# A change to a kernel

A Trainium2 kernel in Tile. Each change is traced through the code before it is run; then its result is given, and at the end why.

## The inputs

From the reference program:

~~~python
D_MODEL = 1024
BATCH = 1
SEQ = 2048
DEPTH = 1
MIX_WIDTH = D_MODEL
ATTN_WIDTH = MIX_WIDTH // 2
SSM_WIDTH = MIX_WIDTH - ATTN_WIDTH
HEAD_DIM = 64
N_Q_HEADS = ATTN_WIDTH // HEAD_DIM
N_KV_HEADS = 2
KV_GROUP = N_Q_HEADS // N_KV_HEADS
WINDOW = 128
BLOCK = 128
ROPE_THETA = 500000.0
ROT_DIM = HEAD_DIM // 4
SSM_GROUP_CH = 16
N_SSM_GROUPS = SSM_WIDTH // SSM_GROUP_CH
SSM_STATE = 64
DT_MIN = 0.001
DT_MAX = 0.1
D_FF = 128 * ((8 * D_MODEL // 3 + 127) // 128)
CONV_WIDTH = 3
NORM_EPS = 1e-5
Q_COLS = N_Q_HEADS * HEAD_DIM
KV_COLS = N_KV_HEADS * HEAD_DIM
IN_COLS = Q_COLS + 2 * KV_COLS + SSM_WIDTH
MASK_VALUE = -1e30
kernel_name = "hybrid_swa_sink_s5_convffn"
_first_inputs = setup_inputs
_narrow_inputs = setup_inputs
~~~

The reference program's inputs, by name, type and shape:

~~~text
x: float32 [1, 2048, 1024]
ln1_g: float32 [1, 1024]
w_in: float32 [1, 1024, 1280]
b_in: float32 [1, 1280]
sinks: float32 [1, 8]
lam_re: float32 [1, 32, 64]
lam_im: float32 [1, 32, 64]
log_step: float32 [1, 32]
ssm_b_re: float32 [1, 32, 64, 16]
ssm_b_im: float32 [1, 32, 64, 16]
ssm_c_re: float32 [1, 32, 16, 64]
ssm_c_im: float32 [1, 32, 16, 64]
ssm_d: float32 [1, 32, 16]
w_glu: float32 [1, 512, 512]
b_glu: float32 [1, 512]
g_attn: float32 [1, 512]
g_ssm: float32 [1, 512]
w_out: float32 [1, 1024, 1024]
ln2_g: float32 [1, 1024]
w_up: float32 [1, 1024, 5632]
conv_w: float32 [1, 3, 5632]
conv_b: float32 [1, 5632]
w_down: float32 [1, 2816, 1024]
lnf_g: float32 [1024]
~~~

## The kernel

This version passes the check below. Parts that the changes do not touch are left out, as marked.

~~~python
from contextlib import ExitStack
import numpy as np
import concourse.bass as bass
import concourse.tile as tile
from concourse import mybir
from concourse._compat import with_exitstack
F32 = mybir.dt.float32
F32R = mybir.dt.float32r
U32 = mybir.dt.uint32
AF = mybir.ActivationFunctionType
ALU = mybir.AluOpType
AX = mybir.AxisListType
P = 128
L = 2048
D = 1024
NB = L // P
KT = D // P
DH = 64
NH = 8
NKV = 2
QC, KC, SW = 512, 128, 512
G, PST, CH = 32, 64, 16
T = 8
NCH = L // T
DF = 2816
NF = DF // P
HT, HF = L // 2, L // 4
EPS = 1e-5
NEG = -1e30
C_IDN, C_MQ, C_MC, C_ONE = 0, 128, 256, 384
C_DM = C_ONE + 2
C_N = C_DM + CH
C_SH = C_N
C_ALL = C_SH + 1024
def constants():
# ... lines 36 to 47 left out
    inv = (500000.0 ** (-np.arange(8) * 2.0 / 16)).astype(np.float32)
    ang = np.arange(L, dtype=np.float32)[:, None] * inv[None]
    cos, sin = np.cos(ang.astype(np.float64)), np.sin(ang.astype(np.float64))
    rope = np.stack([np.concatenate([cos, cos], -1), np.concatenate([-sin, sin], -1)], 1)
    rope = rope.reshape(NB, P, 2, 16).transpose(1, 0, 2, 3)
    return c, np.ascontiguousarray(rope.astype(np.float32))
def f(ap):
    return ap.bitcast(F32)
@with_exitstack
def trunk(ctx, tc, a, out):
    nc = tc.nc
    V, S, Q, E, Y = nc.vector, nc.scalar, nc.gpsimd, nc.tensor, nc.sync
    PS = bass.MemoryType.PSUM
    DR = bass.MemoryType.DRAM
    def pool(stack, name, bufs=1, **kw):
        return stack.enter_context(tc.tile_pool(name=name, bufs=bufs, reuse_waits="tile", **kw))
    cst = pool(ctx, "cst", side="right")
    sm = pool(ctx, "sm", 4, side="right")
    dr = ctx.enter_context(tc.tile_pool(name="dr", bufs=1, space=DR))
    ps = pool(ctx, "ps", 1, space=PS)
    def bank(nm, shape):
        return ps.tile(shape, F32, name=nm, bufs=2 if nm in ("ps", "pz") else 1)
    cc = cst.tile([P, C_N], F32, name="cc")
    idn = cc[:, C_IDN:C_IDN + P]
    ones = cc[:, C_ONE:C_ONE + 2]
    mhalf = cst.tile([P, 4], F32, name="mhalf")
    Q.memset(mhalf, -0.5)
    cw = cst.tile([P, 6 * NF], F32, name="cw")
    cb = cst.tile([P, 2 * NF], F32, name="cb")
    rad = cst.tile([P, 2, G], F32, name="rad")
    GB = 2
    NJ = G // GB
    us_d = dr.tile([G * CH, T, NCH], F32, name="us_d")
    ys_d = dr.tile([G * CH, T, NCH], F32, name="ys_d")
    tb_d = dr.tile([NJ, P, 4, NCH], F32, name="tb_d")
    m_d = dr.tile([NJ, P, 2, 2, GB, P], F32, name="m_d")
    d_d = dr.tile([NJ // 2, P, 2, 2 * GB, P], F32, name="d_d")
    qk_d = dr.tile([NB, P, 24, DH], F32, name="qk_d")
    v_d = dr.tile([NB, P, 4, NKV, DH], F32, name="v_d")
    h_d = dr.tile([NB, P, D], F32, name="h_d")
    h2_d = dr.tile([4, P, KT, HF], F32, name="h2_d")
    act_d = dr.tile([NB // 2, P, NF, 2 * P], F32, name="act_d")
    def bcast(src, n):
        return src.rearrange("(o n) -> o n", o=1).broadcast_to([P, n])
    def ts_(o, i, s1, o0, s2=None, o1=None, eng=None):
        (eng or V).tensor_scalar(out=o, in0=i, scalar1=s1, scalar2=s2, op0=o0, **({} if o1 is None else {"op1": o1}))
    def tt_(o, x, y, op, eng=None):
        (eng or V).tensor_tensor(out=o, in0=x, in1=y, op=op)
    def stt_(o, x, s, y, o0, o1):
        V.scalar_tensor_tensor(out=o, in0=x, scalar=s, in1=y, op0=o0, op1=o1)
    def rstd_of(ss, n):
        s4 = sm.tile([P, 4], F32, name="rs")
        v, y, t, r = (s4[:, i:i + 1] for i in range(4))
        ts_(v, ss, 1.0 / n, ALU.mult, EPS, ALU.add)
        tt_(y, v, mhalf[:, 0:1], ALU.pow, Q)
        stt_(t, y, v, y, ALU.mult, ALU.mult)
        stt_(r, t, -3.0, y, ALU.add, ALU.mult)
        return r
    def split(hi, lo, x, eng=None):
        S.copy(out=hi, in_=x)
        tt_(lo, x, f(hi), ALU.subtract, eng)
    left, right = ExitStack(), ExitStack()
    wp = pool(right, "wp", side="right")
    xa = pool(right, "xa", 2, side="right")
    wus = ExitStack()
    wu = pool(wus, "wu", side="right")
    sp = pool(left, "sp")
    tps = ExitStack()
    tp = pool(tps, "tp")
    ln1 = sp.tile([P, KT], F32, name="ln1")
    b_u = sp.tile([P, 4], F32, name="b_u")
    w_h = {n: pl.tile([P, KT, w], F32R, name=f"w{n}_h") for n, w, pl in (("u", SW, wu), ("q", 768, wp))}
    w_l = {n: pl.tile([P, KT, w], F32R, name=f"w{n}_l") for n, w, pl in (("u", SW, wu), ("q", 768, wp))}
    b_qkv = wp.tile([P, 768], F32, name="b_qkv")
    rope = wp.tile([P, NB, 2, 16], F32, name="rope")
    x_ts = {}
    def load_x(b):
        x_t = xa.tile([P, D], F32, name="x_t")
        Y.dma_start(out=x_t, in_=a["x"][0, b * P:(b + 1) * P, :])
        x_ts[b] = x_t
    raws = [xa.tile([P, SW], F32, name="u_t", bufs=4) for _ in range(4)]
    t = xa.tile([P, 24 * DH], F32, name="qx", bufs=1)
    raws += [t[:, i * SW:(i + 1) * SW] for i in range(3)] + [xa.tile([P, SW], F32, name="vx", bufs=1)]
    def load_w(n, k):
        c0, w = (768, SW) if n == "u" else (0, 768)
        raw = raws.pop(0) if raws else xa.tile([P, w], F32, name="qf")
        Y.dma_start(out=raw, in_=a["w_in"][0, k * P:(k + 1) * P, c0:c0 + w])
        if n == "u" and k in (3, 5, 7):
            S.activation(out=raw, in_=raw, func=AF.Copy, scale=ln1[:, k:k + 1])
            Q.tensor_copy(out=w_h[n][:, k, :], in_=raw)
            tt_(w_l[n][:, k, :], raw, f(w_h[n][:, k, :]), ALU.subtract, Q)
            return
        S.activation(out=w_h[n][:, k, :], in_=raw, func=AF.Copy, scale=ln1[:, k:k + 1])
        stt_(w_l[n][:, k, :], raw, ln1[:, k:k + 1], f(w_h[n][:, k, :]), ALU.mult, ALU.subtract)
    load_x(0)
    Y.dma_start(out=cc, in_=a["consts"][:, 0:C_N])
    Y.dma_start(out=ln1, in_=a["ln1_g"][0].rearrange("(k p) -> p k", p=P))
    S.mul(out=ln1, in_=ln1, mul=-0.5)
    load_w("u", 0)
    load_x(1)
    for k in range(1, KT):
        load_w("u", k)
    Y.dma_start(out=b_u, in_=a["b_in"][0, 768:].rearrange("(k p) -> p k", p=P))
    u_t = None
    def norm_in(g):
        hi = xa.tile([P, KT, 2 * P], F32R, name="hnT_hi")
        lo = xa.tile([P, KT, 2 * P], F32R, name="hnT_lo")
        for b in (2 * g, 2 * g + 1):
            if b not in x_ts:
                load_x(b)
            x_t = x_ts.pop(b)
            hn = xa.tile([P, D], F32, name="hn", bufs=1)
            ss = sm.tile([P, 1], F32, name="ss")
            dump = hn if g else tp.tile([P, D], F32, name="cn")
            S.activation(out=dump, in_=x_t, func=AF.Square, accum_out=ss)
            r = rstd_of(ss, D)
            ts_(hn, x_t, r, ALU.mult)
            for hf in range(2):
                pt = bank(("pp", "px", "po", "ps")[(b * 2 + hf) % 4] if g == 0 else "pp", [P, 4, P])
                for j in range(4):
                    k = hf * 4 + j
                    E.transpose(out=pt[:, j, :], in_=hn[:, k * P:(k + 1) * P], identity=idn)
                ks = slice(hf * 4, hf * 4 + 4)
                ts = slice((b % 2) * P, (b % 2 + 1) * P)
                split(hi[:, ks, ts], lo[:, ks, ts], pt)
        return hi, lo
    def proj_u(g, hi, lo):
        nonlocal u_t
        for j in range(4):
            pu = bank("pz", [P, 2 * P])
            cs = slice(j * P, (j + 1) * P)
            n = 0
            for k in range(KT):
                for l, r in ((w_h, hi), (w_h, lo), (w_l, hi)):
                    E.matmul(out=pu, lhsT=l["u"][:, k, cs], rhs=r[:, k, :], start=n == 0, stop=n == 3 * KT - 1)
                    n += 1
            if g % 2 == 0 and j == 0:
                u_t = [xa.tile([P, T, 64], F32, name="u_t", bufs=4) for _ in range(4)]
            S.activation(out=u_t[j][:, :, (g % 2) * 32:(g % 2 + 1) * 32].rearrange("p t k -> p k t"),
                         in_=pu.rearrange("p (k t) -> p k t", t=T), func=AF.Identity, bias=b_u[:, j:j + 1])
            if g % 2 == 1:
                c0 = (g // 2) * 64
                Y.dma_start(out=us_d[j * P:(j + 1) * P, :, c0:c0 + 64], in_=u_t[j])
    vlast = {}
    def proj_qkv(b, hi, lo):
        en = V if b >= NB - 2 else Q
        ts = slice((b % 2) * P, (b % 2 + 1) * P)
        pq = bank("pi", [P, 512])
        pkv = bank("ps", [P, 256])
        n = 0
        for k in range(KT):
            for l, r in ((hi, w_h), (hi, w_l), (lo, w_h)):
                st, sp_ = n == 0, n == 3 * KT - 1
                E.matmul(out=pq, lhsT=l[:, k, ts], rhs=r["q"][:, k, 0:512], start=st, stop=sp_)
                E.matmul(out=pkv, lhsT=l[:, k, ts], rhs=r["q"][:, k, 512:768], start=st, stop=sp_)
                n += 1
        qf = xa.tile([P, 768], F32, name="qf")
        stt_(qf[:, 0:QC], pq, 0.125, b_qkv[:, 0:QC], ALU.mult, ALU.add)
        tt_(qf[:, QC:768], pkv, b_qkv[:, QC:768], ALU.add)
        x = qf[:, 0:640].rearrange("p (h d) -> p h d", d=DH)
        ra = xa.tile([P, 10, 16], F32, name="ra", bufs=1)
        rb = xa.tile([P, 10, 16], F32, name="rb", bufs=1)
        rc, rs = (rope[:, b, i, :].rearrange("p (o d) -> p o d", o=1).broadcast_to([P, 10, 16]) for i in range(2))
        tt_(ra, x[:, :, 0:16], rc, ALU.mult, en)
        tt_(rb[:, :, 0:8], x[:, :, 8:16], rs[:, :, 0:8], ALU.mult, en)
        tt_(rb[:, :, 8:16], x[:, :, 0:8], rs[:, :, 8:16], ALU.mult, en)
        tt_(x[:, :, 0:16], ra, rb, ALU.add, en)
        qx = xa.tile([P, 24, DH], F32R, name="qx", bufs=1)
        q2 = qx[:, 0:16].rearrange("p (h x) d -> p h x d", x=2)
        k4 = qx[:, 16:].rearrange("p (v x y) d -> p v x y d", x=2, y=2)
        split(q2[:, :, 0], q2[:, :, 1], x[:, 0:8])
        for y in range(2):
            split(k4[:, :, 0, y], k4[:, :, 1, y], x[:, 8:10], en)
        Y.dma_start(out=qk_d[b], in_=f(qx))
        v = qf[:, 640:768].rearrange("p (h d) -> p h d", d=DH)
        vx = xa.tile([P, 4, NKV, DH], F32R, name="vx", bufs=1)
        split(vx[:, 0], vx[:, 1], v, en)
        n = 2
        if b - 1 in vlast:
            dv = xa.tile([P, NKV, DH], F32, name="dv", bufs=1)
            tt_(dv, v, vlast.pop(b - 1), ALU.subtract, en)
            split(vx[:, 2], vx[:, 3], dv, en)
            n = 4
        Y.dma_start(out=v_d[b, :, 0:n], in_=f(vx[:, 0:n]))
        vlast[b] = v
    hnT = {}
    def pass_a(g):
        hnT[g] = norm_in(g)
        if 0 < g < NB // 2 - 1:
            both_qkv(g - 1)
        proj_u(g, *hnT[g])
    def both_qkv(g):
        for b in (2 * g, 2 * g + 1):
            proj_qkv(b, *hnT[g])
    aux = cst.tile([P, 20], F32, name="aux")
    sink, nsink, g_a = aux[:, 0:NH], aux[:, NH:2 * NH], aux[:, 16:20]
    snk = wp.tile([P, NH], F32, name="snk")
    Y.dma_start(out=snk, in_=bcast(a["sinks"][0], NH))
    Y.dma_start(out=g_a, in_=a["g_attn"][0].rearrange("(k p) -> p k", p=P))
    s5 = snk.rearrange("p (v i r) -> p v i r", v=NKV, r=2)
    for r in range(2):
        V.tensor_copy(out=sink.rearrange("p (v r i) -> p v r i", v=NKV, r=2)[:, :, r, :], in_=s5[:, :, :, r])
    ts_(nsink, sink, -1.0, ALU.mult)
    ts_(g_a, g_a, -0.5, ALU.mult)
    pass_a(0)
    for k in range(KT):
        load_w("q", k)
    Y.dma_start(out=b_qkv, in_=bcast(a["b_in"][0, 0:768], 768))
    Y.dma_start(out=rope, in_=a["rope"])
    ts_(b_qkv[:, 0:QC], b_qkv[:, 0:QC], 0.125, ALU.mult)
    pass_a(1)
    H0, H1 = slice(0, PST), slice(PST, P)
    shm = sp.tile([P, T, P], F32R, name="shm")
    for h in range(2):
        shf = tp.tile([P, T // 2, P], F32, name="shf")
        Y.dma_start(out=shf, in_=a["consts"][:, C_SH + h * 512:C_SH + (h + 1) * 512].rearrange("p (t m) -> p t m", m=P))
        S.copy(out=shm[:, h * 4:h * 4 + 4], in_=shf)
    lt = tp.tile([G, 2, 2, PST], F32, name="lt")
    for i, nm in enumerate(("lam_re", "lam_im")):
        for d in range(2):
            Y.dma_start(out=lt[:, i, d], in_=a[nm][0])
    dt = tp.tile([P, G], F32, name="dt")
    Y.dma_start(out=dt, in_=bcast(a["log_step"][0], G))
    bre = tp.tile([P, G, CH], F32, name="bre")
    bim = tp.tile([P, G, CH], F32, name="bim")
    for t_, nm in ((bre, "ssm_b_re"), (bim, "ssm_b_im")):
        for hs in (H0, H1):
            Y.dma_start(out=t_[hs], in_=a[nm][0].rearrange("g p c -> p g c"))
    cn = tp.tile([P, 4, 2, 2, PST], F32, name="cn")
    for i, nm in enumerate(("ssm_c_re", "ssm_c_im")):
        for d in range(2):
            Y.dma_start(out=cn[:, :, i, d, :],
                        in_=a[nm][0].rearrange("g c p -> (g c) p").rearrange("(j r) p -> r j p", r=P))
    dsk = sp.tile([P, G, CH], F32, name="dsk")
    Y.dma_start(out=dsk, in_=bcast(a["ssm_d"][0].rearrange("g c -> (g c)"), G * CH))
    m2 = cc[:, C_DM:C_DM + CH].rearrange("p (o c) -> p o c", o=1).broadcast_to([P, G, CH])
    tt_(dsk, dsk, m2, ALU.mult, Q)
    cr = tp.tile([6 * NF // 2, 3, P], F32, name="cr")
    Y.dma_start(out=cr[:, 0:2], in_=a["conv_w"][0].rearrange("t (s p) -> (t s) p", p=P).rearrange("(s r) p -> r s p", s=2))
    Y.dma_start(out=cr[0:2 * NF, 2], in_=a["conv_b"][0].rearrange("(f p) -> f p", p=P))
# ... lines 288 to 296 left out
    lam = tp.tile([P, 2, G], F32, name="lam")
    V.tensor_copy(out=lam, in_=pl)
    cT = sp.tile([P, 2, G * CH], F32, name="cT")
# ... lines 300 to 304 left out
    cS = sp.tile([P, G * CH], F32, name="cS")
# ... lines 306 to 308 left out
    ang = tp.tile([P, 2, G], F32, name="ang")
# ... lines 310 to 314 left out
    def tmp(n):
        return tp.tile([P, 2, G], F32, name="tr_" + n)
    MAGIC = 12582912.0
    nq, fl, red, z2, sn, cs_, od = (tmp(n) for n in ("nq", "fl", "red", "z2", "sn", "cs", "od"))
    ts_(nq, ang, float(2 / np.pi), ALU.mult, MAGIC, ALU.add)
    ts_(nq, nq, MAGIC, ALU.subtract)
    stt_(red, nq, -1.5703125, ang, ALU.mult, ALU.add)
    stt_(red, nq, -4.837512969970703125e-4, red, ALU.mult, ALU.add)
    stt_(red, nq, -7.54978995489188216e-8, red, ALU.mult, ALU.add)
    ts_(fl, nq, 0.25, ALU.mult, -0.375, ALU.add)
    ts_(fl, fl, MAGIC, ALU.add)
    ts_(fl, fl, MAGIC, ALU.subtract)
    stt_(nq, fl, -4.0, nq, ALU.mult, ALU.add)
    tt_(z2, red, red, ALU.mult)
# ... lines 329 to 357 left out
    pw = tp.tile([P, 2, G, T + 1], F32, name="pw")
# ... lines 359 to 362 left out
    pt1 = tp.tile([P, G, 4], F32, name="pt1")
    def cmul(ore, oim, xre, xim, yre, yim, t1, eng=None):
        tt_(ore, xre, yre, ALU.mult, eng)
        tt_(t1, xim, yim, ALU.mult, eng)
        tt_(ore, ore, t1, ALU.subtract, eng)
        tt_(oim, xre, yim, ALU.mult, eng)
        tt_(t1, xim, yre, ALU.mult, eng)
        tt_(oim, oim, t1, ALU.add, eng)
# ... lines 371 to 378 left out
    V.tensor_copy(out=xm[:, 1], in_=pw[:, 1, :, 1])
    tt_(den, lam, lam, ALU.mult)
    tt_(den[:, 0], den[:, 0], den[:, 1], ALU.add)
    V.reciprocal(out=den[:, 0], in_=den[:, 0])
# ... lines 383 to 387 left out
    tt_(den[:, 1], xm[:, 0], lam[:, 1], ALU.mult)
    tt_(fc[:, 1], fc[:, 1], den[:, 1], ALU.subtract)
    tt_(fc[:, 1], fc[:, 1], den[:, 0], ALU.mult)
    bb = sp.tile([P, 2, G, CH], F32, name="bb")
    bt = tp.tile([P, G, CH], F32, name="bt")
    fb = [fc[:, i].rearrange("p (g o) -> p g o", o=1).broadcast_to([P, G, CH]) for i in range(2)]
    cmul(bb[:, 0], bb[:, 1], bre, bim, fb[0], fb[1], bt, eng=Q)
    p1, p2, q1, q2 = (sp.tile([P, G, T], F32, name=n) for n in ("p1", "p2", "q1", "q2"))
# ... lines 396 to 405 left out
    ph = tp.tile([P, 8, 2, G], F32, name="ph")
    V.tensor_copy(out=ph[:, 0, 0], in_=cos_[:, 1])
    V.tensor_copy(out=ph[:, 0, 1], in_=sin_[:, 1])
    for j in range(7):
        sq2 = tmp("sin")
        tt_(sq2, ph[:, j], ph[:, j], ALU.mult)
        stt_(ph[:, j + 1, 1], ph[:, j, 0], 2.0, ph[:, j, 1], ALU.mult, ALU.mult)
        tt_(ph[:, j + 1, 0], sq2[:, 0], sq2[:, 1], ALU.subtract)
    NP = G // 2
    php = sp.tile([P, 8, 2, NP], F32, name="php")
    for i, hs in enumerate((H0, H1)):
        S.copy(out=php[hs].rearrange("p i x g -> p (i x) g"),
               in_=ph[hs].rearrange("p i x (g r) -> p (i x) g r", r=2)[:, :, :, i])
    nsn = sp.tile([P, 3, NP], F32, name="nsn")
    S.mul(out=nsn, in_=php[:, 5:8, 1], mul=-1.0)
    NT0 = 32
    tb0 = sp.tile([P, 2, NP, NT0], F32, name="tb0")
    tb1 = tp.tile([P, NP, NT0 // 2], F32, name="tb1")
# ... lines 424 to 432 left out
    def bc(x):
        return x.rearrange("p g (c o) -> p g c o", o=1).broadcast_to(sh4)
    def bt_(x):
        return x.rearrange("p g (o t) -> p g o t", o=1).broadcast_to(sh4)
    def tables(j):
        tb = mt.tile([P, 3, NCH], F32, name="tb", bufs=2)
        t2 = mt.tile([P, 2, NCH // 2], F32, name="tt2", bufs=2)
        S.copy(out=tb[:, 0:2, 0:NT0], in_=tb0[:, :, j, :])
        for i in range(5, 8):
            n = 1 << i
            lo, hi = slice(0, n), slice(n, 2 * n)
            c_, s_ = (php[:, i, x, j:j + 1] for x in range(2))
            S.mul(out=t2[:, 0, lo], in_=tb[:, 1, lo], mul=nsn[:, i - 5, j:j + 1])
            S.mul(out=t2[:, 1, lo], in_=tb[:, 0, lo], mul=s_)
            stt_(tb[:, 0:2, hi], tb[:, 0:2, lo], c_, t2[:, :, lo], ALU.mult, ALU.add)
        S.mul(out=tb[:, 2], in_=tb[:, 1], mul=-1.0)
        Y.dma_start(out=tb_d[j, :, 0:2], in_=tb[:, 0:2])
        Y.dma_start(out=tb_d[j, :, 2:4], in_=tb[:, 0:3:2])
    kt = None
    def matrices(j):
        nonlocal kt
        gs = slice(j * GB, (j + 1) * GB)
        fs = slice(j * GB * CH, (j + 1) * GB * CH)
        w = mt.tile(sh4, F32, name="w")
        nn = mt.tile(sh4, F32, name="nn")
        b0, b1 = bc(bb[:, 0, gs]), bc(bb[:, 1, gs])
        c0, c1 = (bc(cT[:, i, fs].rearrange("p (g c) -> p g c", c=CH)) for i in range(2))
        for o, x0, x1, y0, y1, eng in ((w, b0, b1, p1, p2, None), (nn, c0, c1, q1, q2, Q)):
            t4 = mt.tile(sh4, F32, name="t4" if eng is None else "t4q")
            tt_(o, x0, bt_(y0[:, gs]), ALU.mult, eng)
            tt_(t4, x1, bt_(y1[:, gs]), ALU.mult, eng)
            tt_(o, o, t4, ALU.add, eng)
        m_ = mt.tile([P, 2, 2, GB, P], F32R, name="m_", bufs=2)
        pt = bank("px", [P, GB, P])
        for i in range(GB):
            E.transpose(out=pt[:, i, :], in_=w[:, i].rearrange("p c t -> p (c t)"), identity=idn)
        split(m_[:, 0, 0], m_[:, 0, 1], pt)
        split(m_[:, 1, 0], m_[:, 1, 1], nn.rearrange("p g c t -> p g (c t)"), Q)
        pk = bank("po", [P, GB, CH])
        for i in range(GB):
            gi = j * GB + i
            E.matmul(out=pk[:, i, :], lhsT=w[:, i].rearrange("p c t -> p (c t)"), rhs=cS[:, gi * CH:(gi + 1) * CH],
                     start=True, stop=True)
        if j % 2 == 0:
            kt = mt.tile([P, 2, GB * CH], F32, name="kt", bufs=2)
        tt_(kt[:, j % 2], pk.rearrange("p g c -> p (g c)"), dsk[:, gs].rearrange("p g c -> p (g c)"), ALU.add)
        Y.dma_start(out=m_d[j], in_=f(m_))
        if j % 2 == 0:
            return
        dm = mt.tile([P, 2, 2 * GB, P], F32R, name="dm")
        kx = mt.tile([P, 2, 2 * GB * CH], F32R, name="kx", bufs=2)
        split(kx[:, 0], kx[:, 1], kt.rearrange("p j c -> p (j c)"))
        for h in range(2):
            pd = bank(("px", "po")[h], [P, 4, 2, 2 * GB * CH])
            for t in range(4):
                E.matmul(out=pd[:, t], lhsT=shm[:, h * 4 + t], rhs=kx, start=True, stop=True)
            S.copy(out=dm.rearrange("p x g (c t) -> p t x (g c)", t=T)[:, h * 4:h * 4 + 4], in_=pd)
        Y.dma_start(out=d_d[j // 2], in_=f(dm))
    j = 0
    for g in range(2, NB // 2 - 2):
        pass_a(g)
        while j < NJ and j < (g - 1) * 5:
            tables(j)
            matrices(j)
            j += 1
    pass_a(NB // 2 - 2)
    while j < NJ:
        tables(j)
        matrices(j)
        j += 1
    left.close()
    sst = ExitStack()
    H0, H1 = slice(0, PST), slice(PST, P)
    N1 = NCH - 1
    given = {}
    def load_m(j):
        ct = s2.tile([P, GB, 2, NCH], F32, name="ct")
        m_ = s2.tile([P, 4, 2, GB, P], F32R, name="ms")
        Y.dma_start(out=f(m_[:, 0:2]), in_=m_d[j])
        Y.dma_start(out=f(m_[:, 2]), in_=d_d[j // 2, :, :, j % 2 * GB:(j % 2 + 1) * GB])
        tb = tb_d[j].rearrange("(i p) x k -> p i x k", i=GB)
        Y.dma_start(out=ct[H0], in_=tb[:, :, 0:2])
        Y.dma_start(out=ct[H1], in_=tb[:, :, 2:4])
        Y.dma_start(out=f(m_[H0, 3]), in_=m_d[j, H1, 1])
        Y.dma_start(out=f(m_[H1, 3]), in_=m_d[j, H0, 1])
        given[j] = [ct, m_]
    def load_u(j):
        u = s2.tile([P, GB, NCH], F32, name="u")
        Y.dma_start(out=u, in_=us_d[j * GB * CH:(j + 1) * GB * CH].rearrange("(g c) t k -> (c t) g k", c=CH))
        given[j].append(u)
    def load_ssm(j):
        load_m(j)
        load_u(j)
    def ssm(j):
        fs = slice(j * GB * CH, (j + 1) * GB * CH)
        ct, m_, u = given.pop(j)
        uh = s2.tile([P, GB, NCH], F32R, name="uh")
        ul = s2.tile([P, GB, NCH], F32R, name="ul")
        split(uh, ul, u, V)
        for i in range(GB):
            gi = j * GB + i
            pv = bank("pz", [P, NCH])
            for n, (l, r) in enumerate(((0, uh), (0, ul), (1, uh))):
                E.matmul(out=pv, lhsT=m_[:, 0, l, i], rhs=r[:, i], start=n == 0, stop=n == 2)
            vv = s2.tile([P, 2, NCH], F32, name="vv")
            v1, v2 = vv[:, 0], vv[:, 1]
            tt_(v1[:, 0:N1], pv[:, 0:N1], ct[:, i, 0, 1:], ALU.mult)
            for ha, hb in ((H0, H1), (H1, H0)):
                tt_(v2[ha, 0:N1], pv[hb, 0:N1], ct[ha, i, 1, 1:], ALU.mult)
            tt_(v1[:, 0:N1], v1[:, 0:N1], v2[:, 0:N1], ALU.add, Q)
            z = zb[gi % 2]
            V.tensor_tensor_scan(out=z[:, 1:], data0=rad[:, 1, gi:gi + 1].broadcast_to([P, N1]), data1=v1[:, 0:N1],
                                 initial=0.0, op0=ALU.mult, op1=ALU.add)
            zh = s2.tile([P, 2, NCH], F32R, name="zh")
            zl = s2.tile([P, 2, NCH], F32R, name="zl")
            zz = z.rearrange("p (o k) -> p o k", o=1).broadcast_to([P, 2, NCH])
            tt_(vv, zz, ct[:, i], ALU.mult, V if j < 2 else Q)
            split(zh, zl, vv)
            py = bank("pz", [P, NCH])
            n = 0
            for mt_, rh, rl in ((2, uh[:, i], ul[:, i]), (1, zh[:, 0], zl[:, 0]), (3, zh[:, 1], zl[:, 1])):
                for l, r in ((0, rh), (0, rl), (1, rh)):
                    E.matmul(out=py, lhsT=m_[:, mt_, l, i], rhs=r, start=n == 0, stop=n == 8)
                    n += 1
            S.copy(out=u[:, i], in_=py)
        Y.dma_start(out=ys_d[fs].rearrange("(g c) t k -> (c t) g k", c=CH), in_=u)
    pass_a(NB // 2 - 1)
    wus.close()
    gws = ExitStack()
    gy = pool(ctx, "gy", 2)
    s2 = pool(sst, "s2", 2)
    idrs = [s2.tile([P, P], F32R, name="idr", bufs=1)]
    S.copy(out=idrs[0], in_=idn)
    zb = [s2.tile([P, NCH], F32, name=f"zb{i}", bufs=1) for i in range(2)]
    for z in zb:
        Q.memset(z[:, 0:1], 0.0)
    for j in range(2):
        load_ssm(j)
    qkvs, keys, vals, turned = {}, {}, {}, {}
    def load_qkv(b):
        q = gy.tile([P, 16, DH], F32R, name="yt")
        k = gy.tile([P, 8, DH], F32R, name="yh")
        Y.dma_start(out=f(q), in_=qk_d[b, :, 0:16])
        Y.dma_start(out=f(k), in_=qk_d[b, :, 16:])
        qkvs[b] = q, k
    for b in range(2):
        load_qkv(b)
    def kb_(x, w):
        return x.rearrange("p (o k) -> p o k", o=1).broadcast_to([P, w, P])
    def load_v(b, vs, ds):
        Y.dma_start(out=f(vs[:, 1::2]), in_=v_d[b, :, 0:2].rearrange("p x v d -> p (x v) d"))
        if ds is not None:
            Y.dma_start(out=f(ds[:, 1::2]), in_=v_d[b, :, 2:4].rearrange("p x v d -> p (x v) d"))
        vals[b] = vs, ds
    def padded(t, x, kv, r):
        n = 2 * (x * NKV + kv) + 1 - r
        return t[:, n:n + 2].rearrange("p x d -> p (x d)")
    def attention(b):
        qt, kk = turned.pop(b)
        vs, ds = vals[b]
        early = b == 0
        k0 = P if b == 0 else 0
        po = bank("po", [P, 4, P])
        for kv in range(NKV):
            if early:
                s = xa.tile([P, 4, P], F32, name="u_t", bufs=4)
# ... lines 599 to 611 left out
            m = sm.tile([P, 4], F32, name="m")
            den = sm.tile([P, 4], F32, name="den")
            if early:
                e = sm.tile([P, 4], F32, name="e")
# ... lines 616 to 620 left out
            else:
                s = s[:, kv]
                V.tensor_reduce(out=m, in_=s, axis=AX.X, op=ALU.max, negate=True)
                w = ap_.tile([P, 4, P + 1], F32, name="w")
# ... lines 625 to 638 left out
            if early:
                t2 = xa.tile([P, 2, 4, P], F32R, name="hn", bufs=1)
                th, tl = t2[:, 0], t2[:, 1]
            else:
                th = ap_.tile([P, 4, P], F32R, name="th")
                tl = ap_.tile([P, 4, P], F32R, name="tl")
            split(th, tl, pt)
            if b == 0:
                terms = [(vs, 0, th), (vs, 1, th), (vs, 0, tl)]
            else:
                mh = ap_.tile([P, 4, P], F32R, name="mh")
                ml = ap_.tile([P, 4, P], F32R, name="ml")
                for o, i in ((mh, th), (ml, tl)):
                    Q.affine_select(out=o, in_=i, compare_op=ALU.is_ge, fill=0.0, base=0,
                                    pattern=[[0, 4], [1, P]], channel_multiplier=-1)
                vp = vals[b - 1][0]
                terms = [(vp, 0, th), (vp, 1, th), (vp, 0, tl), (ds, 0, mh), (ds, 1, mh), (ds, 0, ml)]
            for n, (l, x, w) in enumerate(terms):
                for r in range(2):
                    E.matmul(out=po[:, kv * 2:kv * 2 + 2, :], lhsT=padded(l, x, kv, r), rhs=w[:, r * 2:r * 2 + 2, :],
                             start=n + r == 0, stop=n + r == len(terms))
        return po
    def attention_end(po):
        th = oa.tile([P, 4, P], F32R, name="ath")
        tl = oa.tile([P, 4, P], F32R, name="atl")
        split(th, tl, po)
        return th, tl, sumsq(po)
    def attention_in(b):
        (q, k), idr = qkvs.pop(b), idrs[0]
        qt = gy.tile([P, 8, P], F32R, name="yl")
        for h in range(2):
            pt = bank("px", [P, 4, P])
            for j in range(4):
                n = (h * 4 + j) * 2
                E.transpose(out=pt[:, j, :].bitcast(F32R), in_=q[:, n:n + 2].rearrange("p x d -> p (x d)"), identity=idr)
            S.copy(out=qt[:, 4 * h:4 * h + 4], in_=pt)
        kk = keys.pop(b, None) or gy.tile([P, NKV, 2, 2 * P], F32R, name="sm_")
        pt = bank("px", [P, NKV, 2, P])
        for kv in range(NKV):
            for x in range(2):
                n = kv * 4 + x * 2
                E.transpose(out=pt[:, kv, x, :].bitcast(F32R), in_=k[:, n:n + 2].rearrange("p x d -> p (x d)"), identity=idr)
        S.copy(out=kk[:, :, :, P:], in_=pt)
        if b < NB - 1:
            keys[b + 1] = gy.tile([P, NKV, 2, 2 * P], F32R, name="sm_")
            V.tensor_copy(out=keys[b + 1][:, :, :, 0:P], in_=kk[:, :, :, P:])
        turned[b] = qt, kk
    v0 = xa.tile([P, 2 * NKV * 2 + 1, DH], F32R, name="x_t")
    Q.memset(f(v0[:, 0::2]), 0.0)
    load_v(0, v0, None)
    for b in range(NB - 4, NB):
        proj_qkv(b, *hnT[b // 2])
        if b == NB - 4:
            ssm(0)
            load_ssm(2)
        elif b == NB - 2:
            attention_in(0)
            po0 = attention(0)
    right.close()
    oa = pool(ctx, "oa", 2, side="right")
    pbs, pcs = ExitStack(), ExitStack()
    ap_ = pool(pcs, "ap_", 2, side="right")
    wo = pool(pbs, "wo", side="right")
    vpad = [ap_.tile([P, 2 * NKV * 2 + 1, DH], F32R, name=f"vpad{i}", bufs=1) for i in range(5)]
    for t in vpad:
        Q.memset(f(t[:, 0::2]), 0.0)
    def next_v(b):
        load_v(b, vpad[b % 3], vpad[3 + b % 2] if b > 0 else None)
    slots = [ap_.tile([P, NKV, 4, P + 1], F32, name=f"s{i}", bufs=1) for i in range(2)]
    for t in slots:
        Q.tensor_copy(out=t[:, :, :, P], in_=sink.rearrange("p (v h) -> p v h", v=NKV))
    idrs[0] = ap_.tile([P, P], F32R, name="idr", bufs=1)
    S.copy(out=idrs[0], in_=idn)
    w_oh = wo.tile([P, 4, D], F32R, name="w_oh")
    w_ol = wo.tile([P, 4, D], F32R, name="w_ol")
    def out_half(th, tl, wh, wl, done, nms=("pi", "pi")):
        for c in range(2):
            po = bank(nms[c], [P, 512])
            cs = slice(c * 512, (c + 1) * 512)
            n = 0
            for k in range(4):
                for l, r in ((th, wh), (th, wl), (tl, wh)):
                    E.matmul(out=po, lhsT=l[:, k, :], rhs=r[k][:, cs], start=n == 0, stop=n == 11)
                    n += 1
            done(po, cs)
    def xh(shape=None):
        return oa.tile(shape or [P, D], F32, name="xh")
    def xt(shape=None):
        return oa.tile(shape or [P, D], F32, name="xt", bufs=1)
    def sumsq(t, scale=1.0):
        sq = oa.tile([P, 4, P], F32, name="sq")
        S.activation(out=sq, in_=t, func=AF.Square, scale=scale)
        tt_(sq[:, 0:2], sq[:, 0:2], sq[:, 2:4], ALU.add, Q)
        return sq
    def rstd_by_token(sq, nm):
        pn = bank(nm, [P, 2])
        for i in range(2):
            E.matmul(out=pn, lhsT=sq[:, i, :], rhs=ones, start=i == 0, stop=i == 1)
        return rstd_of(pn[:, 0:1], 512)
    def load_wo(k):
        raw = xh()
        Y.dma_start(out=raw, in_=a["w_out"][0, k * P:(k + 1) * P, :])
        S.activation(out=raw, in_=raw, func=AF.Copy, scale=g_a[:, k:k + 1])
        split(w_oh[:, k, :], w_ol[:, k, :], raw, Q)
    def attn_out(b, th, tl, sq):
        x_t = xh()
        Y.dma_start(out=x_t, in_=a["x"][0, b * P:(b + 1) * P, :])
        r = rstd_by_token(sq, "pi")
        out_half(th, tl, [w_oh[:, k] for k in range(4)], [w_ol[:, k] for k in range(4)],
                 lambda po, cs: stt_(x_t[:, cs], po, r, x_t[:, cs], ALU.mult, ALU.add))
        Y.dma_start(out=h_d[b], in_=x_t)
    def w4(nm, shape=None):
        return [gw.tile(shape or [P, D], F32R, name=nm + x, bufs=3) for x in "hl"]
    def load_gate():
        g_s = gw.tile([P, 4], F32, name="g_s")
        bg = gw.tile([P, 4], F32, name="bg")
        Y.dma_start(out=g_s, in_=a["g_ssm"][0].rearrange("(k p) -> p k", p=P))
        Y.dma_start(out=bg, in_=a["b_glu"][0].rearrange("(k p) -> p k", p=P))
# ... lines 757 to 759 left out
        for k in range(4):
            if k % 2 == 0:
                t4 = w4("uw", [P, 2, SW])
            raw = xt() if k % 2 else oa.tile([P, D], F32, name="ln", bufs=1)
            Y.dma_start(out=raw[:, 0:SW], in_=a["w_glu"][0, k * P:(k + 1) * P, :])
            split(t4[0][:, k % 2], t4[1][:, k % 2], raw[:, 0:SW], Q)
            for x in range(2):
                wg[x].append(t4[x][:, k % 2])
        for k in range(4):
            raw = xt() if k % 2 else oa.tile([P, D], F32, name="ln", bufs=1)
            Y.dma_start(out=raw, in_=a["w_out"][0, 512 + k * P:512 + (k + 1) * P, :])
            for x, t in zip((wsh, wsl), w4("dw" if k < 3 else "uw")):
                x.append(t)
            ts_(wsh[k], raw, g_s[:, k:k + 1], ALU.mult)
            stt_(wsl[k], raw, g_s[:, k:k + 1], f(wsh[k]), ALU.mult, ALU.subtract)
        return wg, wsh, wsl, bg
    NQ = L // 256
    ygs, hns = {}, {}
    yts = {}
    def d_load(q):
        k0 = q * 256 // T
        yts[q] = gy.tile([P, 4, T, 32], F32, name="yt")
        for j in range(4):
            Y.dma_start(out=yts[q][:, j], in_=ys_d[j * P:(j + 1) * P, :, k0:k0 + 32])
    def d_gelu(q):
        yt = yts.pop(q)
        yg = yt.rearrange("p j t k -> p j (t k)")
        S.activation(out=yg, in_=yg, func=AF.Gelu_apprx_tanh)
        yh = gy.tile([P, 4, 256], F32R, name="yh")
        yl = gy.tile([P, 4, 256], F32R, name="yh")
        split(yh, yl, yg)
        ygs[q] = yg, yh, yl
    def d_gate(q):
        yg, yh, yl = ygs[q]
        sm_ = gy.tile([P, 4, 32, T], F32, name="sm_")
        for o in range(4):
            pg = bank("pz", [P, 256])
            n = 0
            for k in range(4):
                for l, r in ((wg[0], yh), (wg[0], yl), (wg[1], yh)):
                    E.matmul(out=pg, lhsT=l[k][:, o * P:(o + 1) * P], rhs=r[:, k], start=n == 0, stop=n == 11)
                    n += 1
            S.activation(out=pg, in_=pg, func=AF.Tanh, bias=bg[:, o:o + 1], scale=0.5)
            stt_(sm_[:, o].rearrange("p k t -> p t k"), pg.rearrange("p (t k) -> p t k", t=T), 1.0,
                 yg[:, o].rearrange("p (t k) -> p t k", t=T), ALU.add, ALU.mult)
        ygs[q] = sm_.rearrange("p o k t -> p o (k t)")
    for b in range(2):
        next_v(b)
    ssm(1)
    load_ssm(3)
    for k in range(4):
        load_wo(k)
    j = J0 = 2
    SB = 14
    ats = {0: attention_end(po0)}
    for b in range(NB):
        if b + 2 < NB:
            load_qkv(b + 2)
        if b == SB:
            sst.close()
            gw = pool(gws, "gw")
            wg, wsh, wsl, bg = load_gate()
        if b > 0:
            attention_in(b)
        if b == NB - 1:
            for q in range(2):
                d_load(q)
            d_gelu(0)
            d_gate(0)
            d_gelu(1)
            d_load(2)
        if b not in ats:
            ats[b] = attention_end(attention(b))
        if b + 2 < NB:
            next_v(b + 2)
        while j < NJ and (j - J0) * SB < (b + 1) * (NJ - J0):
            ssm(j)
            if j + 2 < NJ:
                load_ssm(j + 2)
            j += 1
        if b > 0:
            attn_out(b - 1, *ats.pop(b - 1))
    attn_out(NB - 1, *ats.pop(NB - 1))
    pbs.close()
    pcs.close()
    acc = pool(ctx, "acc", side="right")
    ln2 = oa.tile([P, D], F32, name="ln", bufs=1)
    Y.dma_start(out=ln2, in_=bcast(a["ln2_g"][0], D))
    S.mul(out=ln2, in_=ln2, mul=-0.5)
    def d_out(q, t):
        b = q * 2 + t
        s3 = ygs[q][:, :, t * P:(t + 1) * P]
        sh = oa.tile([P, 4, P], F32R, name="ath")
        sl = oa.tile([P, 4, P], F32R, name="atl")
        split(sh, sl, s3)
        ht = gy.tile([P, D], F32, name="yl")
        Y.dma_start(out=ht, in_=h_d[b])
        r = rstd_by_token(sumsq(s3, 0.5), "ps")
        out_half(sh, sl, wsh, wsl, lambda po, cs: stt_(ht[:, cs], po, r, ht[:, cs], ALU.mult, ALU.add), ("pi", "po"))
        Y.dma_start(out=h_d[b], in_=ht)
        hn = xh() if t else acc.tile([P, D], F32, name="sums", bufs=2)
        ss = sm.tile([P, 1], F32, name="ss")
# ... lines 862 to 865 left out
    def d_turn(b):
        hn = hns.pop(b)
        h2f = xt([P, KT, P])
        for hf in range(2):
            pt = bank("px" if hf else "pp", [P, 4, P])
            for j in range(4):
                k = hf * 4 + j
                E.transpose(out=pt[:, j, :], in_=hn[:, k * P:(k + 1) * P], identity=idn)
            S.copy(out=h2f[:, hf * 4:hf * 4 + 4], in_=pt)
        Y.dma_start(out=h2_d[b // 4, :, :, (b % 4) * P:(b % 4 + 1) * P], in_=h2f)
    NP = 7
# ... lines 877 to 880 left out
    def stage(nm):
        return acc.tile([P, 4, HF], F32, name=nm)
    def fixed(load, kh, les="VQVQVQQ"):
        def blk(nm, i, j):
            t = stage(nm)[:, 0:kh]
            load(t, i, j)
            return t
        def op(n, t):
            pl = acc if n < 4 else ef
            hi, lo = (pl.tile([P, 4, HF], F32R, name=f"r{n}{x}")[:, 0:kh] for x in "hl")
            eng = {"V": V, "Q": Q}[les[n]]
            for k0 in range(0, kh, 2):
                ks = slice(k0, min(k0 + 2, kh))
                split(hi[:, ks], lo[:, ks], t[:, ks], eng)
            return hi, lo
        p, q = blk("sg0", 0, 0), blk("sg1", 0, 1)
        yield None
        yield op(0, p)
        tt_(q, q, p, ALU.subtract)
        yield op(1, q)
        p = blk("sg0", 1, 1)
        tt_(p, p, q, ALU.subtract)
        yield op(2, p)
        q = blk("sg1", 0, 0)
        tt_(q, p, q, ALU.subtract)
        yield op(3, q)
        q = blk("sg1", 1, 0)
        yield op(4, q)
        tt_(p, q, p, ALU.subtract)
        q = blk("sg1", 1, 1)
        yield op(5, q)
        yield op(6, p)
    slot = [0, 0]
    def halves(kh):
        nm = ("sq", "ath", "atl", "xt", "ln")[slot[0] % 5]
        slot[0] += 1
        if nm in ("xt", "ln"):
            t = oa.tile([P, 2, 4, P], F32R, name=nm, bufs=1)
            return t[:, 0, 0:kh], t[:, 1, 0:kh]
        return [oa.tile([P, 4, P], F32R, name=nm)[:, 0:kh] for _ in range(2)]
    def raw4(shape):
        slot[1] += 1
        return gy.tile(shape, F32, name=("yh", "yt")[slot[1] % 2])
    def moving(a11, a12, a21, a22):
        kh = a11.shape[1]
        x = acc.tile([P, 2, 4, P], F32, name="sums", bufs=2)
        s3, s2_ = x[:, 0, 0:kh], x[:, 1, 0:kh]
        def op(t):
            hi, lo = halves(kh)
            split(hi, lo, t, Q)
            return hi, lo
        yield op(a11)
        tt_(s3, a11, a21, ALU.subtract)
        tt_(a21, a21, a22, ALU.add)
        yield op(a21)
        tt_(s2_, a21, a11, ALU.subtract)
        yield op(s2_)
        yield op(s3)
        yield op(a12)
        tt_(s2_, a12, s2_, ALU.subtract)
        yield op(s2_)
        yield op(a22)
    turn = [0, 0]
    def mm_bank(n):
        k = int(n == 1)
        turn[k] += 1
        return bank((("ps", "pz"), ("pi", "po"))[k or n == 5][turn[k] % 2], [P, HF])
    def pair(ops, res, cs, nxt=None, more=None):
        m5 = {}
        for n in range(NP):
            hi, lo = res[n]
            kh = hi.shape[1]
            for s_, o in enumerate(ops):
                ah, al = next(o)
                b = mm_bank(n)
                m = 0
                for k in range(kh):
                    for l, r in ((ah, hi), (ah, lo), (al, hi)):
                        E.matmul(out=b, lhsT=l[:, k], rhs=r[:, k], start=m == 0, stop=m == 3 * kh - 1)
                        m += 1
                c = cs[s_]
                if n == 0:
                    S.copy(out=c[0], in_=b)
                elif n == 1:
                    m5[s_] = b
                else:
                    o, i = ((1, 0), (2, 1), (0, 0), (1, 1), (2, 2))[n - 2]
                    tt_(c[o], b, c[i], ALU.add)
                if n == 3:
                    tt_(c[3], m5[s_], c[2], ALU.add)
                    tt_(c[1], m5.pop(s_), c[1], ALU.add)
                if more is not None and n in (2, 3):
                    more[s_](n)
            if nxt is not None:
                nxt.append(next(nxt[0]))
    def up_load(fx):
        given_up[fx] = []
        for fc_ in (fx, NF + fx):
            raw = raw4([P, KT, P])
            mark[0] = Y.dma_start(out=raw, in_=w_up[:, :, fc_ * P:(fc_ + 1) * P])
            given_up[fx].append(raw)
    def h2_load(hb):
        return lambda t, i, j: Y.dma_start(out=t, in_=h2_d[hb * 2 + j, :, i * 4:i * 4 + 4, :])
    b0 = fixed(h2_load(0), 4, "VVVVVVV")
    res = []
    for q in range(NQ):
# ... lines 987 to 1001 left out
        if q == NQ // 2 + 1:
            next(b0)
            for _ in range(4):
                res.append(next(b0))
    for b in (NB - 2, NB - 1):
        d_turn(b)
    gws.close()
    ef = pool(ctx, "ef")
    carry = cc[:, C_MQ:C_MQ + 4 * NF].rearrange("p (f i t) -> p f i t", i=2, t=2)
    def up_step(fx):
        if fx not in given_up:
            up_load(fx)
        yield from moving(*(t[:, i:i + 4] for t in given_up.pop(fx) for i in (0, 4)))
    def up_place(hb, fx):
        u = [gy.tile([P, HT + 2], F32, name=nm) for nm in ("yl", "sm_")]
        for i in range(2):
            if hb == 0:
                Q.memset(u[i][:, 0:2], 0.0)
            else:
                Q.tensor_copy(out=u[i][:, 0:2], in_=carry[:, fx, i])
        return u, [u[i][:, 2 + j * HF:2 + (j + 1) * HF] for i in range(2) for j in range(2)]
    def up_end(hb, fx, u):
# ... lines 1024 to 1026 left out
        act = oa.tile([P, HT], F32, name="xh")
# ... lines 1028 to 1041 left out
        Y.dma_start(out=act_d[hb * 4:hb * 4 + 4, :, fx, :].rearrange("q p t -> p q t"),
                    in_=act.rearrange("p (q t) -> p q t", t=2 * P))
    KG = [(0, 4), (8, 4), (16, 3)]
    def dn_load(f0, kh):
        return lambda t, i, j: Y.dma_start(
            out=t, in_=a["w_down"][0, (f0 + i * kh) * P:(f0 + (i + 1) * kh) * P, j * HF:(j + 1) * HF].rearrange("(k p) c -> p k c", p=P))
    builds = [b0, fixed(h2_load(1), 4)] + [fixed(dn_load(*g), g[1]) for g in KG]
    while len(res) < NP:
        res.append(next(b0))
    def pass_of(n, pairs):
        nonlocal res
        nx = builds[n + 1] if n + 1 < len(builds) else None
        for i, (steps, end) in enumerate(pairs):
            nxt = [nx] if nx and i == len(pairs) - 1 else None
            ops, cs = steps()
            pair(ops, res, cs[0], nxt, *cs[2:])
            if i == len(pairs) - 3 and nx:
                with tc.issue_after(mark[0].ins):
                    next(nx)
# ... lines 1061 to 1063 left out
    for hb in range(2):
        def up_pair(fx):
            def steps():
                ps_ = [up_place(hb, fx + i) for i in range(2)]
                return [up_step(fx + i) for i in range(2)], ([c for _, c in ps_], [u for u, _ in ps_])
            def end(us):
                for i, u in enumerate(us):
                    up_end(hb, fx + i, u)
            return steps, end
        pass_of(hb, [up_pair(fx) for fx in range(0, NF, 2)])
    lnf = None
    def dn_step(q, f0, kh):
        t = []
        for i in range(2):
            raw = raw4([P, 4, 2 * P])
            mark[0] = Y.dma_start(out=raw[:, 0:kh], in_=act_d[q, :, f0 + i * kh:f0 + (i + 1) * kh, :])
            t.append([raw[:, 0:kh, j * P:(j + 1) * P] for j in range(2)])
        yield from moving(t[0][0], t[1][0], t[0][1], t[1][1])
    def dn_place(q, last):
        h = [gy.tile([P, HT + 2], F32, name=nm)[:, 0:D] for nm in ("yl", "sm_")]
        c = [h[i][:, j * HF:(j + 1) * HF] for i in range(2) for j in range(2)]
        h0 = [oa.tile([P, D], F32, name="xh") for _ in range(2)]
        for i in range(2):
            Y.dma_start(out=h0[i], in_=h_d[2 * q + i])
        def more(n):
            for i in (0,) if n == 2 else (1, 2, 3):
                tt_(c[i], c[i], h0[i // 2][:, (i % 2) * HF:(i % 2 + 1) * HF], ALU.add, V if last else (V, Q)[i % 2])
        return h, c, more
    def dn_end(q, h, last):
# ... lines 1093 to 1096 left out
        for t in range(2):
            ss = sm.tile([P, 2], F32, name="ss2")
            dump = acc.tile([P, 4, HF], F32, name=f"sg{t}")
# ... lines 1100 to 1108 left out
    for g, (f0, kh) in enumerate(KG):
        if g == len(KG) - 1:
            lnf = acc.tile([P, D], F32, name="lnf")
            Y.dma_start(out=lnf, in_=bcast(a["lnf_g"], D))
            S.mul(out=lnf, in_=lnf, mul=-0.5)
        def dn_pair(q, w):
            def steps():
                last = q == NB // 2 - 1 and g == len(KG) - 1
                ps_ = [dn_place(q + i, last) for i in range(w)]
                hs, cs, more = zip(*ps_)
                return [dn_step(q + i, f0, kh) for i in range(w)], (cs, hs, more)
            def end(hs):
                for i, h in enumerate(hs):
                    dn_end(q + i, h, g == len(KG) - 1)
            return steps, end
        cut = [(q, 2) for q in range(0, NB // 2, 2)]
        if g == len(KG) - 1:
            q, _ = cut.pop()
            cut += [(q, 1), (q + 1, 1)]
        pass_of(2 + g, [dn_pair(*c) for c in cut])
_INS = ["x", "ln1_g", "w_in", "b_in", "sinks", "lam_re", "lam_im", "log_step", "ssm_b_re", "ssm_b_im",
        "ssm_c_re", "ssm_c_im", "ssm_d", "w_glu", "b_glu", "g_attn", "g_ssm", "w_out", "ln2_g",
        "w_up", "conv_w", "conv_b", "w_down", "lnf_g"]
def kernel(**inputs):
# ... lines 1133 to 1139 left out
    for n, v in given.items():
        arrays[f"in_{n}_dram"] = v
        aps[n] = nc.dram_tensor(f"in_{n}_dram", v.shape, mybir.dt.from_np(v.dtype), kind="ExternalInput").ap()
    o = nc.dram_tensor("out_0_dram", (1, L, D), F32, kind="ExternalOutput").ap()
# ... lines 1144 to 1148 left out
~~~

## The check

Each version is built for the chip and then run in the instruction-level simulator with its race detector on. The run must end, and the outputs must be finite and agree with the reference within bounds. A version can fail by a data race, a semaphore race, a deadlock, NaN or inf, wrong values, a read of memory that it has not written, or a refusal by the build. The simulator fills memory that was never written with NaN and refuses most reads of bytes that still belong to an earlier tile. Tile gives a tile its slot at its first write; tiles of one tag take their slots in the order in which the code first writes them, while other ready work may be reordered; a deadlock over slots is found when the kernel is built.

## Change 1, to the kernel above

~~~diff
--- before.py
+++ after.py
@@ -85,6 +85,7 @@
     qk_d = dr.tile([NB, P, 24, DH], F32, name="qk_d")
     v_d = dr.tile([NB, P, 4, NKV, DH], F32, name="v_d")
     h_d = dr.tile([NB, P, D], F32, name="h_d")
+    hn_d = dr.tile([2, 2, P, KT, 2 * P], F32, name="hn_d")
     h2_d = dr.tile([4, P, KT, HF], F32, name="h2_d")
     act_d = dr.tile([NB // 2, P, NF, 2 * P], F32, name="act_d")
     def bcast(src, n):
@@ -127,7 +128,7 @@
         x_ts[b] = x_t
     raws = [xa.tile([P, SW], F32, name="u_t", bufs=4) for _ in range(4)]
     t = xa.tile([P, 24 * DH], F32, name="qx", bufs=1)
-    raws += [t[:, i * SW:(i + 1) * SW] for i in range(3)] + [xa.tile([P, SW], F32, name="vx", bufs=1)]
+    raws += [t[:, i * SW:(i + 1) * SW] for i in range(3)] + []
     def load_w(n, k):
         c0, w = (768, SW) if n == "u" else (0, 768)
         raw = raws.pop(0) if raws else xa.tile([P, w], F32, name="qf")
@@ -190,7 +191,7 @@
                 Y.dma_start(out=us_d[j * P:(j + 1) * P, :, c0:c0 + 64], in_=u_t[j])
     vlast = {}
     def proj_qkv(b, hi, lo):
-        en = V if b >= NB - 2 else Q
+        en = Q
         ts = slice((b % 2) * P, (b % 2 + 1) * P)
         pq = bank("pi", [P, 512])
         pkv = bank("ps", [P, 256])
@@ -220,22 +221,35 @@
             split(k4[:, :, 0, y], k4[:, :, 1, y], x[:, 8:10], en)
         Y.dma_start(out=qk_d[b], in_=f(qx))
         v = qf[:, 640:768].rearrange("p (h d) -> p h d", d=DH)
-        vx = xa.tile([P, 4, NKV, DH], F32R, name="vx", bufs=1)
+        vx = xa.tile([P, 2, NKV, DH], F32R, name="vx", bufs=1)
         split(vx[:, 0], vx[:, 1], v, en)
-        n = 2
-        if b - 1 in vlast:
-            dv = xa.tile([P, NKV, DH], F32, name="dv", bufs=1)
-            tt_(dv, v, vlast.pop(b - 1), ALU.subtract, en)
-            split(vx[:, 2], vx[:, 3], dv, en)
-            n = 4
-        Y.dma_start(out=v_d[b, :, 0:n], in_=f(vx[:, 0:n]))
+        Y.dma_start(out=v_d[b, :, 0:2], in_=f(vx[:, 0:2]))
+        if b in (2 * LATE[0] - 1, 2 * LATE[-1] + 2):
+            keep = xa.tile([P, NKV, DH], F32, name="vk" if b < 2 * LATE[0] else "u_t", bufs=1 if b < 2 * LATE[0] else 4)
+            Q.tensor_copy(out=keep, in_=v)
+            v = keep
         vlast[b] = v
+        for c in (b, b + 1):
+            if c - 1 in vlast and c in vlast:
+                dv = xa.tile([P, NKV, DH], F32, name="dv", bufs=1)
+                dx = xa.tile([P, 2, NKV, DH], F32R, name="dx", bufs=1)
+                tt_(dv, vlast[c], vlast.pop(c - 1), ALU.subtract, en)
+                split(dx[:, 0], dx[:, 1], dv, en)
+                Y.dma_start(out=v_d[c, :, 2:4], in_=f(dx))
     hnT = {}
+    LATE = (4, 5)
+    def hn_back(g):
+        hnT[g] = [xa.tile([P, KT, 2 * P], F32R, name="hnT_" + x) for x in ("hi", "lo")]
+        for i, t in enumerate(hnT[g]):
+            Y.dma_start(out=f(t), in_=hn_d[g - LATE[0], i])
     def pass_a(g):
         hnT[g] = norm_in(g)
-        if 0 < g < NB // 2 - 1:
+        if 0 < g <= LATE[0]:
             both_qkv(g - 1)
         proj_u(g, *hnT[g])
+        if g in LATE:
+            for i, t in enumerate(hnT.pop(g)):
+                Y.dma_start(out=hn_d[g - LATE[0], i], in_=f(t))
     def both_qkv(g):
         for b in (2 * g, 2 * g + 1):
             proj_qkv(b, *hnT[g])
@@ -491,7 +505,7 @@
     j = 0
     for g in range(2, NB // 2 - 2):
         pass_a(g)
-        while j < NJ and j < (g - 1) * 5:
+        while j < NJ and j < (g - 1) * 4:
             tables(j)
             matrices(j)
             j += 1
@@ -686,14 +700,19 @@
     v0 = xa.tile([P, 2 * NKV * 2 + 1, DH], F32R, name="x_t")
     Q.memset(f(v0[:, 0::2]), 0.0)
     load_v(0, v0, None)
-    for b in range(NB - 4, NB):
-        proj_qkv(b, *hnT[b // 2])
-        if b == NB - 4:
-            ssm(0)
-            load_ssm(2)
-        elif b == NB - 2:
-            attention_in(0)
-            po0 = attention(0)
+    J0 = 6
+    for i, g in enumerate((6, 7) + LATE):
+        for b in (2 * g, 2 * g + 1):
+            proj_qkv(b, *hnT[g])
+            if b == NB - 1:
+                for c in LATE:
+                    hn_back(c)
+            j = 2 * i + b % 2 - 1
+            if 0 <= j < J0:
+                ssm(j)
+                load_ssm(j + 2)
+    attention_in(0)
+    po0 = attention(0)
     right.close()
     oa = pool(ctx, "oa", 2, side="right")
     pbs, pcs = ExitStack(), ExitStack()
@@ -805,11 +824,9 @@
         ygs[q] = sm_.rearrange("p o k t -> p o (k t)")
     for b in range(2):
         next_v(b)
-    ssm(1)
-    load_ssm(3)
     for k in range(4):
         load_wo(k)
-    j = J0 = 2
+    j = J0
     SB = 14
     ats = {0: attention_end(po0)}
     for b in range(NB):
~~~

### Trace

1. The hunks in order.
 - A new DRAM tile `hn_d` [2, 2, 128, 8, 256].
 - `raws` loses its eighth buffer, tag "vx".
 - `en` in `proj_qkv` is always Q.
 - `vx` shrinks to two planes, and the differences move to a new tile `dx`. `vlast` gains kept copies (tags "vk", "u_t") and a loop over `c in (b, b + 1)`.
 - `LATE = (4, 5)` and `hn_back` appear. `pass_a` spills `hnT` for groups 4 and 5.
 - Pacing of `tables`/`matrices` goes from 5 to 4 per group.
 - The late projection loop covers groups 6, 7, 4, 5 and runs `ssm(0)` to `ssm(5)`. Attention 0 follows it.
 - `ssm(1)` and `load_ssm(3)` are removed from the later place, and the main loop starts from `J0`, now 6.

2. `raws`. The list now holds 4 + 3 = 7 buffers. `load_w("u", k)` pops for k = 0..6. At k = 7 it takes `xa.tile([P, w], F32, name="qf")` with w = 512. The tag "qf" is sized to its largest tile, 768 columns, so 512 fits. The k = 7 branch (`k in (3, 5, 7)`) scales `raw` in place on S and then reads it on Q, all in SBUF. This is legal.

3. `en = Q`. The operands given to `en` are `x`, `rc`, `rs`, `ra`, `rb`, `v`, `dv`, the `vlast` entries and the `split` destinations, all in SBUF. The PSUM reads are `stt_(qf[:, 0:QC], pq, ...)` and `tt_(qf[:, QC:768], pkv, ...)`, which stay on V. The Trainium skill's PSUM page bars GpSimd from PSUM; no such operand arises here. Closed.

4. The spill. `hnT_hi` and `hnT_lo` have two slots each.
 - At g = 4 the slots hold groups 3 and 4. `both_qkv(3)` runs, since 0 < 4 <= 4, then `proj_u(4)`, then the DMAs to `hn_d[0, 0..1]`.
 - At g = 5 group 5 takes group 3's slot, there is no qkv, and the DMAs go to `hn_d[1, 0..1]`.
 - At g = 6 the slot of group 4 is taken after its DMA has read it. At g = 7 the slot of group 5 is taken.
 
 So groups 6 and 7 are resident when the late loop starts. Shapes: `hn_d[g - 4, i]` is [128, 8, 256], equal to the tile, and `f(t)` gives matching dtypes.

5. Could `hn_back` deadlock? It is called at b = 15, after `proj_qkv(15, ...)` has been traced. Group 4's new tiles need group 6's slots, last read by `proj_qkv(13)`. Group 5's need group 7's, last read by `proj_qkv(15)`. Both sets of readers precede in code order and wait on nothing that `hn_back` supplies. The reads of `hn_d` follow their writes through tile dependencies. No cycle.

6. The SSM schedule, with `j = 2 * i + b % 2 - 1`.
 - i = 0: b = 12 gives -1 (skipped), b = 13 gives 0.
 - i = 1: 1, 2. i = 2: 3, 4.
 - i = 3: 5, then 6, which fails `j < J0`.
 
 `ssm(0..5)` run once each and loads reach 7. The initial `load_ssm(0)` and `load_ssm(1)` remain. The main loop starts at j = 6 and loads 8 next. With `(j - J0) * SB < (b + 1) * (NJ - J0)`, j = 15 needs 9·14 = 126 < 10(b + 1), so it runs at b = 12, before `sst.close()` at b = 14. The slower pacing is made up by the second `while j < NJ`, so every `m_d`, `d_d` and `tb_d` plane is still written. Closed.

7. The dictionary `vlast`, early blocks. At b = 0, neither c = 0 nor c = 1 qualifies. At b = 1, c = 1 finds 0 and 1, writes `v_d[1, :, 2:4]` and pops 0. This repeats through b = 7, where 2·4 - 1 = 7 makes `keep` under "vk" with one buffer. Here c = 7 pops 6, leaving {7}.

8. Late blocks in the order 12, 13, 14, 15, 8, 9, 10, 11.
 - b = 12: 2·5 + 2 = 12, so `keep` is made under "u_t". c = 12 needs 11, which is absent; c = 13 needs 13, absent. The dictionary is {7, 12}.
 - b = 13: c = 13 finds 12 and 13. `tt_(dv, vlast[c], vlast.pop(c - 1), ...)` writes difference 13 and pops 12. The dictionary is {7, 13}.
 - b = 14: writes 14, pops 13. b = 15: writes 15, pops 14. The dictionary is {7, 15}.
 - b = 8: c = 8 finds 7 and 8, writes 8, pops 7. c = 9 fails.
 - b = 9 and 10: write 9 and 10.
 - b = 11: c = 11 writes 11 and pops 10. c = 12 finds 11, but key 12 left at b = 13, so the test `c in vlast` fails.

 Does any other line write difference 12? The only writer of planes 2:4 is `Y.dma_start(out=v_d[c, :, 2:4], in_=f(dx))`, and no later `proj_qkv` call exists. `v_d[12, :, 2:4]` is never written.

9. Is that plane read? In the main loop at b = 10, `next_v(12)` calls `load_v(12, vpad[0], vpad[3])`. With `ds` not None it issues `in_=v_d[b, :, 2:4]`. `attention(12)` then uses `(ds, 0, mh), (ds, 1, mh), (ds, 0, ml)` as stationary operands. So the bytes are both read from DRAM and multiplied. They hold the fill, NaN, which would spread into `po`, the sums of squares and the rows of block 12. The first event is the DMA's read of DRAM that the kernel never wrote. It occurs on every schedule, since no write exists to be ordered.

10. The remaining places.
 - The "u_t" copy at b = 12 has its last reader at b = 13. Its slot is therefore free for the two `s` tiles of `attention(0)`, so there is no slot cycle.
 - The "vk" copy is read at b = 8 and taken once only.
 - The values held as views of "qf" (two slots) are read one block later at most, within the two buffers. The leftover key 15 is never read again.
 - In `xa`, "vx" falls from 2048 to 1024 bytes, "dx" adds 1024 and "vk" adds 512: a growth of 512 bytes per partition. The pool total cannot be formed from the printed lines.
 - `attention(0)` leaves `po0` in bank "po" until `attention_end(po0)`. Between them come `next_v` and `load_wo`, and none of these take "po". Parts of `attention` are left out and are not needed here.

11. Weighing. The order changes, the spill, the slots and the SSM renumbering all close. One fault is certain: the kept value of block 12 is popped by block 13 before block 11 can pair with it, so `v_d[12, :, 2:4]` is loaded unwritten. NaN in the output would be its consequence, and that is the alternative label if the load itself goes unreported. The forecast is a failure by a read of never-written memory.

Verdict before the run: it reads memory that it has not written, or goes out of bounds (chance of passing: 4 in 100).

### Result

The version produced NaN or inf.

~~~text
NonfiniteError: v_d_78 has 32768 nan elements, 100%
~~~

## Trying a fix

Steps 8 and 9 found this fault: the 32768 NaN elements of `v_d_78` are 128 · 2 · 2 · 64, exactly planes 2:4 of block 12. A repair must keep entry 12 past block 13; reading `vlast[c - 1]` without popping does so.

~~~diff
--- before.py
+++ after.py
@@ -234,5 +234,5 @@
                 dv = xa.tile([P, NKV, DH], F32, name="dv", bufs=1)
                 dx = xa.tile([P, 2, NKV, DH], F32R, name="dx", bufs=1)
-                tt_(dv, vlast[c], vlast.pop(c - 1), ALU.subtract, en)
+                tt_(dv, vlast[c], vlast[c - 1], ALU.subtract, en)
                 split(dx[:, 0], dx[:, 1], dv, en)
                 Y.dma_start(out=v_d[c, :, 2:4], in_=f(dx))
~~~

At b = 11 both 11 and 12 are present, so difference 12 is written before `next_v(12)`. Without pops each pair is still formed once, when its later member arrives, since no b + 1 is present otherwise. The kept copy holds one of four "u_t" slots until b = 11, before the two tiles of `attention(0)`. `dv` and `dx` are reused once more. No space is added; a hidden race or value fault elsewhere remains the main risk. Chance of passing: 88 in 100.

The patched version passed the check.

The pass confirms the cause and the forecast; the patched version was not run on a chip. The patch cures the fault: the missing difference is now computed and stored, with no ordering added and nothing of the change given up. Leaving entries in the dictionary costs no slot beyond the longer hold of the "u_t" copy. The printed lines show no other place that takes a value before its last use.

## Why change 1 failed

The deciding rule comes from the code: each value serves as subtrahend for the next block and as minuend for its own, so a pop at the first use is safe only if that is also the last. Ascending order protected the passing kernel, since a value's own difference came first.

A chip would be harmed too: nothing writes those DRAM bytes, so `attention(12)` would multiply whatever lay there.

The trace in hindsight. Step 8 decided it, and step 9 named the load of the unwritten plane. Step 6 is false in one reason: with `j < (g - 1) * 4` the loop over g = 2 to 5 allows 16 at g = 5, so it makes all sixteen j itself and the second `while j < NJ` has none to make up; its conclusion that every plane is written stands. Step 11 and the verdict forecast a report of unwritten memory, and step 11 kept NaN for the case that the load itself goes unreported; the result is labelled NaN, yet its message names `v_d`, the tensor that the load reads, so the label missed while the fault was the right one. The spread through `po` in step 9 was not shown, since the message names `v_d`. The doubts closed in steps 4 to 6 are supported by the patched version, which passes with the same spill and SSM order. In step 10 the last reader of the "u_t" copy moves from b = 13 to b = 11 with the patch, still before `attention(0)`. The verdict rested on no left-out line.

To carry over. When a change reorders loop iterations that hand values on through a dictionary with `pop`, replay the keys in the new order and check that every value survives until its last use, and that every DRAM plane later loaded is written.
